# A change to a kernel

A Trainium2 kernel in raw Bass. Each change is traced through the code before it is run; then its result is given, and at the end why.

## The inputs

From the reference program:

~~~python
D_MODEL = 1024
BATCH = 1
SEQ = 1024
DEPTH = 1
HEAD_DIM = 64
N_ATT_HEADS = 6
N_KV_GROUPS = 2
ATT_WIDTH = N_ATT_HEADS * HEAD_DIM
KV_WIDTH = N_KV_GROUPS * HEAD_DIM
N_IDX_HEADS = 8
IDX_DIM = 32
TOPK_MAX = 256
Q_BLOCK = 128
CONV_CHANNELS = 384
SHORT_CONV_K = 3
N_CROSS_HEADS = 4
CROSS_WIDTH = N_CROSS_HEADS * HEAD_DIM
MEM_LEN = 256
N_BRANCHES = 3
D_FF = 2816
FFN_CONV_K = 3
ROPE_THETA = 500000.0
ROPE_FRACTION = 4
NORM_EPS = 1e-6
PROJ_SIZES = (ATT_WIDTH, KV_WIDTH, KV_WIDTH, N_IDX_HEADS * IDX_DIM, IDX_DIM, N_IDX_HEADS,
              3 * CONV_CHANNELS, CROSS_WIDTH, N_BRANCHES * D_MODEL)
PROJ_WIDTH = sum(PROJ_SIZES)
N_MIXERS = 2
N_MEM = 256
MEM_HEADS = 4
MEM_HD = 64
SB_HEADS = 12
SB_HD = 64
SB_BLOCK = 128
HG_HEADS = 6
HG_DK = 128
HG_DV = 128
HG_CHUNK = 64
D_FF_2 = 4 * D_MODEL
D_MIX = SB_HEADS * SB_HD + MEM_HEADS * MEM_HD
SB_PROJ = 3 * SB_HEADS * SB_HD + MEM_HEADS * MEM_HD
N_LAYERS_A = (DEPTH + N_MIXERS - 1) // N_MIXERS
LN_EPS = 1e-5
def setup_inputs(seed=0):
    out = dict(first_inputs(seed))
    for name, value in second_inputs(seed + 1).items():
        if name != "x":
            out[name + "_2"] = value
    return out
def setup_inputs(seed=0):
    import zlib
    import numpy as np
    out = dict(_drawn_inputs(seed))
    spreads = {}
    factors = {'b_gate': 8.0, 'g_mem': 8.0, 'g_ffn': 4.074, 'g_final': 2.702, 'ln_ffn_b_2': 2.782}
    for name, (base, spread) in spreads.items():
        noise = np.random.default_rng([zlib.crc32(name.encode()), seed]).standard_normal(out[name].shape)
        drawn = base * np.exp(spread * noise) if base else spread * noise
        out[name] = __import__('jax').numpy.asarray(drawn.astype(out[name].dtype))
    for name, factor in factors.items():
        out[name] = (out[name] * factor).astype(out[name].dtype)
    return out
~~~

## The kernel

This version passes the check below. Parts that the changes do not touch are left out, as marked.

~~~python
from contextlib import ExitStack
import numpy as np
import concourse.bass as bass
from concourse import mybir
F32 = mybir.dt.float32
F32R = mybir.dt.float32r
ACT = mybir.ActivationFunctionType
ALU = mybir.AluOpType
AX = mybir.AxisListType
P = 128
S = 1024
D = 1024
KB = D // P
TB = S // P
MEM = 256
# ... lines 16 to 24 left out
EPS_RMS, EPS_LN = 1e-6, 1e-5
ALPHA = 2.0 ** 0.25
SCALE = HD ** -0.5
# ... lines 28 to 78 left out
    first, last = DSA_X0[s - 2] - 1, DSA_X0[s - 1] - 2
    return first + (last - first) * j // (REP - 1)
LOGITS_AT = {}
for _n in range(REP * DSA_LEAD, REP * DSA_STEPS):
    LOGITS_AT.setdefault(logits_at(_n // REP, _n % REP), []).append(_n)
# ... lines 84 to 90 stand in the diff
    return [(r + a * half, r + (1 - a) * half, half) for r in range(0, rows, step) for a in range(2)]
# ... lines 92 to 132 left out
def cols(h):
    return slice(0, S) if h is None else slice(512 * h, 512 * h + 512)
# ... lines 135 to 137 left out
def squares_before(norm, k=0, h=None):
    return sum(len(pieces(n)) for n in range(1, norm)) + (place(norm, k, h) if k else 0)
def added_before(norm, k=0, h=None):
    return (sum(1 <= p[0] < KB - 2 for n in range(1, norm) for p in pieces(n))
            + (sum(1 <= p[0] < KB - 2 for p in pieces(norm)[:place(norm, k, h)]) if k else 0))
def summed_before(norm, k=0, h=None):
    return added_before(norm, k, h) - added_before(3)
def halves_before(norm, k=0):
# ... lines 146 to 160 left out
def build(nc, io, out):
    with ExitStack() as ctx:
        base = (nc.sbuf_base + 31) // 32 * 32
        def at(name, shape, dtype, kib):
            return nc.alloc_sbuf_tensor_at(name, shape, dtype, offset=base + int(kib * 1024))
        def sem(name):
            return ctx.enter_context(nc.semaphore(name))
        def pair(name):
            return [sem(f"{name}{s}") for s in range(2)]
        raw = at("raw", [P, RAW, D], F32, 0)
        w_hi = at("w_hi", [P, 2, D], F32R, 8)
        w_lo = at("w_lo", [P, 2, D], F32R, 16)
        a_hi = at("a_hi", [P, KB, S], F32R, 24)
# ... lines 174 to 180 stand in the diff
        zero = at("zero", [P, 8], F32, 111.75)
# ... lines 182 to 191 left out
        x_squares = at("x_squares", [P, KB, 512], F32, Y0 + 74)
        mem_squares = at("mem_squares", [P, KB, MEM], F32, Y0 + 90)
        m_hi = at("m_hi", [P, KB, MEM], F32R, Y0 + 74)
        m_lo = at("m_lo", [P, KB, MEM], F32R, Y0 + 82)
# ... lines 196 to 198 left out
        km_f = at("km_f", [P, 2, MEM], F32, Y0 + 94)
        vm_f = at("vm_f", [P, 2, MEM], F32, Y0 + 96)
        vm_t = at("vm_t", [P, 2, MEM], F32, Y0 + 90)
        m_in = at("m_in", [P, KB, MEM], F32, Y0 + 98)
# ... lines 203 to 216 left out
        x_res = at("x_res", [P, KB, S], F32, Y0)
# ... lines 218 to 241 left out
        t3_lo, t3_low_end = at("t3_lo", [P, 3, 512], F32R, Y0 + 32), at("t3_low_end", [P, 512], F32R, 105)
# ... lines 243 to 253 stand in the diff
        std, rstd = tiny[:, 32:40], tiny[:, 40:48]
        best = tiny[:, 48:96].rearrange("p (b e) -> p b e", e=8)
        taps_act, taps_dve = tiny[:, 96:96 + 6 * FG], tiny[:, 128:128 + 6 * FG]
        wi_f = tiny[:, 160:160 + TB * IDX_H].rearrange("p (i h) -> p i h", h=IDX_H)
        dense = ctx.enter_context(nc.psum_tensor("dense", [P, 2, S], F32))
        side = ctx.enter_context(nc.psum_tensor("side", [P, 2, S], F32))
# ... lines 260 to 264 left out
        x_loaded = [[sem(f"x_loaded{h}{c}") for c in range(4)] for h in range(2)]
# ... lines 266 to 279 stand in the diff
        y2_low = sem("y2_split_by_pool")
# ... lines 281 to 388 left out
        def _(sp):
            sp.dma_start(small[:, :], io["small"]).then_inc(consts_in, 16)
            for name in tuple(MATRICES)[:2]:
                sp.dma_start(mats[name][:, :], io[name]).then_inc(consts_in, 16)
# ... lines 393 to 398 left out
            for name in tuple(MATRICES)[2:]:
                sp.dma_start(mats[name][:, :], io[name]).then_inc(tables_in, 16)
# ... lines 401 to 410 left out
            for h in range(2):
                for k in range(KB):
                    sp.wait_ge(shifted, KB * (2 + h) + k + 1)
                    sp.dma_start(out[:, k, cols(h)], x_res[:, k, cols(h)]).then_inc(out_stored, 16)
# ... lines 415 to 417 left out
        def _(pool):
            def split(t, r, loads):
                pool.wait_ge(weights_loaded[r], loads)
                pool.tensor_tensor(w_hi[:, r % 2, :], raw[:, r, :], zero[:, 0:1].broadcast_to([P, D]), ALU.add).then_inc(weights_rounded, 1)
# ... lines 422 to 497 left out
            def pair_pieces(f):
# ... lines 499 to 507 left out
                pool.tensor_tensor(f_sum[:, :], w21, w22, ALU.add).then_inc(w_combined, 1)
# ... lines 509 to 546 left out
            def weight_pieces(i, c):
# ... lines 548 to 556 left out
                pool.tensor_tensor(w_sum, w21, w22, ALU.add).then_inc(w_combined, 1)
# ... lines 558 to 570 left out
            def weight_group(i):
# ... lines 572 to 584 left out
                for n in range(1, KB // 2):
# ... lines 586 to 589 left out
                    pool.tensor_tensor(w_hi[:, r, :], raw[:, r, :], zero[:, 0:1].broadcast_to([P, D]), ALU.add).then_inc(weights_rounded, 1)
# ... lines 591 to 598 left out
        def _(pe):
# ... lines 600 to 647 left out
            def first_two(t, u, ready, sums=None, spread=None, sums_at=2, spread_at=6, lag=4):
# ... lines 649 to 664 left out
                for m in range(2):
                    for b in range(KB):
                        if m == 0:
# ... lines 668 to 705 stand in the diff
                    pe.wait_ge(weights_split, t + m + 1)
# ... lines 707 to 712 left out
                half_product(t + 1, half_bank(norm, KB - 1, 1), a_hi, a_lo, 1, 0, KB, KB).then_inc(tile_done, 1)
# ... lines 714 to 724 stand in the diff
            for t in range(T_KI, T_MEM):
# ... lines 726 to 730 left out
                if t == 2:
# ... lines 732 to 736 left out
                    pe.wait_ge(mem_scaled, KB)
                    emptied(pe, T_KI)
                    for b in range(TB):
                        last = pe.matmul(side[:, 0, b * IDX_H:b * IDX_H + IDX_H], T[:, 0, b * P:b * P + P],
                                         small[:, SMALL["pick_wi"]:SMALL["pick_wi"] + IDX_H], start=True, stop=True,
                                         skip_group_check=True)
                    last.then_inc(wi_turned, 1)
            def memory_block(t, b):
# ... lines 745 to 748 left out
                last = product(t % 2, halves(dense, t % 2, MEM if own else S), m_hi if own else a_hi, m_lo if own else a_lo,
# ... lines 750 to 1064 left out
            def scores(n):
# ... lines 1066 to 1078 left out
                pe.matmul(z, qs_lo[:, s, q], ks[:, s, k], start=False, stop=True, skip_group_check=True).then_inc(z_ready, 1)
# ... lines 1080 to 1088 left out
            def values(u):
# ... lines 1090 to 1099 left out
                pe.matmul(o, sv[:, head % 3, kb, :], wt_lo[:, u % 2, c0:512], start=False, stop=group_end(u) is not None,
                          skip_group_check=True).then_inc(pv_done, 1)
# ... lines 1102 to 1226 left out
        def _(act):
            met_n = [0]
            def square(norm, k, h, u):
# ... lines 1230 to 1232 left out
                act.activation(T[:, k % 2 if k else 3, cols(h)], x_res[:, k, cols(h)], ACT.Square).then_inc(squares, 1)
            def round_first(t):
                act.wait_ge(tile_done, t - 1)
                act.wait_ge(weights_loaded[t % RAW], 16 * (t // RAW) + 16)
# ... lines 1237 to 1250 stand in the diff
            def normed_high(k, h):
                act.wait_ge(scaled, KB * (2 + h) + k + 1)
                act.activation(a_hi[:, k, cols(h)], normed(k, h), ACT.Copy).then_inc(parts["h2"][0], 1)
            def shift(norm, k, h, bias, which):
                act.wait_ge(scaled, KB * (2 * norm + h) + k + 1)
                act.activation(x_res[:, k, cols(h)], third(k)[:, cols(h)], ACT.Identity, bias=par(bias, k)).then_inc(shifted, 1)
                if which is not None:
                    act.drain()
                    act.activation(a_hi[:, k, cols(h)], x_res[:, k, cols(h)], ACT.Copy).then_inc(parts[which][0], 1)
            act.wait_ge(consts_in, CONSTS)
            def square_input(k, h):
                act.wait_ge(x_loaded[h][k // 2], 16)
                act.activation(x_squares[:, k, :] if h else T[:, k // 2, cols(k % 2)], x_in[:, k, cols(h)], ACT.Square
                               ).then_inc(x_squared, 1)
            for k in range(KB):
                square_input(k, 0)
# ... lines 1267 to 1279 stand in the diff
            for k in range(KB):
                act.activation(mem_squares[:, k, :], m_in[:, k, :], ACT.Square).then_inc(mem_squared, 1)
            def swap_rows(t):
                act.drain()
                for to, at_row, rows in swaps(t):
                    act.dma_start(T[to:to + rows, 3 - t % 2, :], T[at_row:at_row + rows, t % 2, :]).then_inc(swapped[t % 2], 16)
# ... lines 1286 to 1296 left out
            for t in range(T_KI, T_MEM):
# ... lines 1298 to 1300 left out
                act.activation(T[:, t % 2, :], dense[:, t % 2, :], ACT.Copy).then_inc(sums_free[t % 2], 1)
# ... lines 1302 to 1309 stand in the diff
                    swap_rows(t)
                if 2 <= t < T_K + 2:
                    stack_high(t - 2)
            def memory_copy(t, u, n, qc):
                act.wait_ge(tile_done, t + 1)
                dst, width = (km_f[:, n, :], MEM) if n < 2 else (vm_t[:, n - 2, :], MEM) if n < 4 else (qc[:, n - 4, :], S)
# ... lines 1316 to 1329 left out
            def second_exponentials(n):
# ... lines 1331 to 1333 left out
                for q in range(4):
                    e = 4 * (n % 2) + q
                    last = act.activation(T[:, n % 2, q * MEM:q * MEM + MEM], side[:, 0, q * MEM:q * MEM + MEM],
                                          ACT.Exp, bias=neg_max[:, e:e + 1], scale=SCALE,
                                          accum_out=row_sum[:, e:e + 1])
# ... lines 1339 to 1395 left out
            def round_queries(s):
# ... lines 1397 to 1399 left out
                act.activation(qq[group_rows(g), s % DSA_QUERIES, :, :], q_f[group_rows(g), :, i * P:i * P + P], ACT.Copy,
                               scale=-SCALE).then_inc(q_high, 1)
# ... lines 1402 to 1432 left out
            def exponentials(n):
                e = n % 8
                act.wait_ge(d_least, n + 1)
                act.activation(strip_of(n), strip_of(n), ACT.Exp, bias=row_least[:, e:e + 1], scale=-1.0,
                               accum_out=row_sum[:, e:e + 1]).then_inc(d_exp, 1)
# ... lines 1438 to 1466 left out
            for j in range(KB):
# ... lines 1468 to 1471 left out
                if j in (KB // 2 - 2, KB - 2):
                    half = slice(0, KB // 2) if j < KB // 2 else slice(KB // 2, KB)
                    act.dma_start(x_res[:, half, :], io["x_t"][:, half, :]).then_inc(x_back, 16)
            for k in range(KB - 2):
                square(1, k, None, T_WO)
# ... lines 1477 to 1483 stand in the diff
                if k == 3:
                    round_first(T_FF + 1)
                if k == 4:
# ... lines 1487 to 1493 stand in the diff
                for c in range(2):
# ... lines 1495 to 1498 left out
                    act.activation(T[:, slot, :], dense[:, t % 2, :], ACT.Copy, scale=tap(f, c, 0)).then_inc(tap_ready, 1)
# ... lines 1500 to 1534 left out
            def gate_tap(f, h):
# ... lines 1536 to 1538 left out
                act.activation(T[:, 2, cols(h)], T[:, 0, cols(h)], ACT.Copy, scale=tap(f, 0, 0)).then_inc(tap_ready, 1)
            def value_tap(f, h):
                act.wait_ge(product_ready, f)
                if h:
                    act.wait_ge(quad_taken, 3 * (f - FF_PLAIN) + 2)
                    act.activation(T[:, 3, cols(1)], T[:, 1, cols(1)], ACT.Copy, scale=tap(f, 1, 0)).then_inc(tap_ready, 1)
# ... lines 1545 to 1602 left out
            memory_copy(T_KV2, U_KV2, 0, None)
# ... lines 1604 to 1611 stand in the diff
            memory_copy(T_KV2 + 2, U_KV2 + 2, 2, None)
            for h in range(2):
                for k in range(KB):
                    high(2, k, h, x_res[:, k, :], "x2")
# ... lines 1616 to 1620 left out
            act.dma_start(spill_x, x_res[:, :, :]).then_inc(x_spilled, 16)
            def take_q(p, half, heads=range(2)):
# ... lines 1623 to 1627 left out
                for e in heads:
                    if 2 * p + e >= 3:
                        act.wait_ge(z_ready, HEAD_STEPS * (2 * p + e - 2))
                    for d in range(2):
                        last = act.activation(qs_hi[HD * d:HD * d + HD, (2 * p + e) % 3, x], src[HD * e:HD * e + HD, :], ACT.Copy,
                                              scale=SCALE)
# ... lines 1634 to 1666 left out
            for n in range(STICK_STEPS + PV_LAG + 1):
# ... lines 1668 to 1672 left out
                if n == STICK_STEPS:
                    act.dma_start(x_res[:, 0:2, :], spill_x[:, 0:2, :]).then_inc(x_returned[0], 16)
                    act.dma_start(x_res[:, 2:KB, :], spill_x[:, 2:KB, :]).then_inc(x_returned[1], 16)
# ... lines 1676 to 1710 left out
                square(3, k, None, U_OUT2)
# ... lines 1712 to 1718 stand in the diff
                if k == 3:
                    round_first(T_FF2 + 1)
                if k == 4:
# ... lines 1722 to 1728 stand in the diff
                for f in range(FG):
# ... lines 1730 to 1805 left out
            for k in range(KB // 2, KB):
# ... lines 1807 to 1813 stand in the diff
                if k == 2:
# ... lines 1815 to 1822 stand in the diff
            act.wait_ge(out_stored, 2 * KB * 16)
            meet(act, "act", met_n)
        @block.vector
        def _(dve):
            met_n = [0]
            def add_square(norm, k, h):
# ... lines 1829 to 1832 left out
                dve.tensor_tensor(T[:, 3, c], T[:, 3, c], T[:, k % 2, c], ALU.add).then_inc(added, 1)
            def add_residual(norm, k, h, u):
# ... lines 1835 to 1838 left out
                if k > 1:
# ... lines 1840 to 1866 stand in the diff
                dve.reciprocal(rstd[:, b], std[:, b]).then_inc(rstd_ready, 1)
            def scale_part(norm, k, h, src, dst, gain, used=None):
                c = cols(h)
                if k == 0:
                    dve.wait_ge(spread_ready, 2 * norm + h + 1)
                if used is not None and k >= 3:
                    dve.wait_ge(used, k - 2 + KB * h)
                dve.scalar_tensor_tensor(dst[:, c], src[:, c], par(gain, k), side[:, 0 if norm >= 3 else 1, c], ALU.mult, ALU.mult
                                         ).then_inc(scaled, 1)
            def low_part(k, h, src, which):
                c = cols(h)
# ... lines 1878 to 1884 stand in the diff
                if k >= 3:
                    dve.wait_ge(shifted, KB * (2 * (norm - 3) + h) + k - 2)
                scale_part(norm, k, h, x_res[:, k, :], third(k), gain)
# ... lines 1888 to 1890 left out
            def scale_input(k, h):
# ... lines 1892 to 1905 stand in the diff
                scale_input(k, 1)
                if k:
                    low_part(k - 1, 1, x_in[:, k - 1, :], "h")
# ... lines 1909 to 1925 stand in the diff
                                         ).then_inc(mem_scaled, 1)
# ... lines 1927 to 1930 left out
            def rotate(t, dst, rows=P):
                tab, r, c, other = 0 if t < T_K else 2, slice(0, rows), t % 2, 3 - t % 2
                dve.wait_ge(swapped[c], 16 * sum(len(swaps(u)) for u in range(c, t + 1, 2)))
                dve.tensor_tensor(T[r, other, :], T[r, other, :], rope_tab[r, tab + 1, :], ALU.mult)
                dve.tensor_tensor(dst, T[r, c, :], rope_tab[r, tab, :], ALU.mult)
                dve.drain()
                return dve.tensor_tensor(dst, dst, T[r, other, :], ALU.add)
# ... lines 1938 to 1950 left out
            dve.tensor_copy(tiny[:, 160:160 + TB * IDX_H], side[:, 0, 0:TB * IDX_H])
# ... lines 1952 to 1960 left out
            for n in range(IDX_STEPS):
# ... lines 1962 to 1965 left out
                if h == 0:
                    dve.tensor_scalar(sc, T[:, n % 2, 0:w], wi_f[:, i, h:h + 1], None, ALU.mult).then_inc(rel_used, 1)
# ... lines 1968 to 1974 left out
                dve.tensor_tensor(score[:, e - P:e], score[:, e - P:e], mats["causal_q"][:, :],
                                  ALU.add if i >= TOPK // P else ALU.subtract)
# ... lines 1977 to 2005 left out
            def memory_max(n):
# ... lines 2007 to 2010 left out
                dve.tensor_scalar(neg_max[:, e:e + 4], row_max[:, e:e + 4], -SCALE, None, ALU.mult).then_inc(lg_max, 1)
# ... lines 2012 to 2086 left out
            def gate_blocks(i):
                for j in range(2):
# ... lines 2089 to 2095 left out
                    dve.tensor_tensor(g1, dense[:, (t + 3) % 2, :], g1, ALU.mult).then_inc(sums_free[(t + 3) % 2], 1)
                    dve.wait_ge(tile_done, i * 8 + (t + 4))
                    dve.tensor_tensor(g2, side[:, j, :], g2, ALU.mult).then_inc(branch_free[j], 1)
                    dve.drain()
                    dve.tensor_tensor(g1, g1, g2, ALU.add).then_inc(part_ready, 1)
# ... lines 2101 to 2103 left out
            def mask(n):
# ... lines 2105 to 2113 left out
                dve.tensor_tensor_reduce(out=strip_of(n), in0=side[:, n % 2, 0:P * (i + 1)], in1=sc, scale=1.0, scalar=-TAKEN,
                                         op0=ALU.add, op1=ALU.min, accum_out=row_least[:, e:e + 1]).then_inc(d_least, 1)
            def normalise(n):
# ... lines 2117 to 2120 left out
                dve.tensor_scalar(strip_of(n), strip_of(n), inv_sum[:, e:e + 1], None, ALU.mult).then_inc(d_probs, 1)
# ... lines 2122 to 2151 left out
            def evict_half(norm, k, h, u, add):
                c = cols(h)
                if h is None:
                    add(k, c, dense[:, u % 2, :]).then_inc(sums_free[u % 2], 1)
# ... lines 2156 to 2158 left out
                add(k, c, half_bank(norm, k, h)).then_inc(half_evicted if h == 0 else sums_free[u % 2], 1)
            def add_out(k, h):
# ... lines 2161 to 2164 left out
                evict_half(1, k, h, T_WO + k, lambda k, c, src: dve.tensor_tensor(x_res[:, k, c], x_res[:, k, c], src, ALU.add))
# ... lines 2166 to 2172 left out
            def scale_normed(k, h):
                if k == 0:
                    dve.wait_ge(spread_ready, 2 + h + 1)
                dve.scalar_tensor_tensor(normed(k, h), x_res[:, k, cols(h)], par("g_ffn", k), side[:, 1, cols(h)], ALU.mult, ALU.mult
                                         ).then_inc(scaled, 1)
            def normed_low(k, h):
# ... lines 2179 to 2185 stand in the diff
                scale_normed(k, 0)
                if k:
# ... lines 2188 to 2194 stand in the diff
                scale_normed(k, 1)
# ... lines 2196 to 2198 left out
            def down(i, t0, u0, per, n0, behind=None, scale=1.0, tiles=KB):
                for n in range(tiles):
# ... lines 2201 to 2205 left out
                    if scale == 1.0:
                        dve.tensor_tensor(x_res[:, n, :], x_res[:, n, :], dense[:, u % 2, :], ALU.add
                                          ).then_inc(sums_free[u % 2], 1)
                    else:
                        dve.scalar_tensor_tensor(x_res[:, n, :], x_res[:, n, :], scale, dense[:, u % 2, :], ALU.mult, ALU.add
# ... lines 2211 to 2213 left out
            def plain_taps(f, branches=range(2)):
                for c in branches:
                    u, slot = up_at(f) + c, 2 * (f % 2) + c
                    dve.wait_ge(tap_ready, 2 * f + c + 1)
                    for d in (1, 2):
                        last = dve.scalar_tensor_tensor(T[:, slot, d:S], dense[:, u % 2, 0:S - d], tap(f, c, d), T[:, slot, d:S],
                                                        ALU.mult, ALU.add)
# ... lines 2221 to 2224 left out
            def inner_product(f, g, v):
                dve.wait_ge(acted, f + 1)
                dve.tensor_tensor(g, g, v, ALU.mult).then_inc(product_ready, 1)
# ... lines 2228 to 2230 left out
            def take_down(g, n):
# ... lines 2232 to 2236 left out
                dve.tensor_tensor(x_res[:, n, :], x_res[:, n, :], dense[:, u % 2, :], ALU.add).then_inc(sums_free[u % 2], 1)
            def pair_heads(f):
# ... lines 2239 to 2242 left out
                dve.tensor_tensor(T[:, 0, 0:512], quad_bank(1), part_copies[:, 0, :], ALU.add).then_inc(quad_taken, 1)
# ... lines 2244 to 2250 left out
                dve.tensor_tensor(T[:, 1, 512:S], own, part_copies[:, 2, :], ALU.add).then_inc(quad_taken, 1)
                dve.wait_ge(piece_done, 6 * k + 6)
                dve.tensor_tensor(T[:, 0, 512:S], quad_bank(2), part_copies[:, 1, :], ALU.add).then_inc(quad_taken, 1)
# ... lines 2254 to 2325 left out
            for n in range(KB):
                take_down(DOWNS - 1, n)
# ... lines 2328 to 2335 stand in the diff
                    scale_part(2, k, h, x_res[:, k, :], x_res[:, k, :], "g_final")
                    if k:
                        low_part(k - 1, h, x_res[:, k - 1, :], "x2")
                low_part(KB - 1, h, x_res[:, KB - 1, :], "x2")
            def take_q(p, half, heads=range(2)):
                src, x = project_bank(p, 0, half), slice(512 * half, 512 * half + 512)
                dve.wait_ge(q_rounded, 2 * p + half + 1)
                for e in heads:
                    r, s = slice(HD * e, HD * e + HD), (2 * p + e) % 3
                    for d in range(2):
                        last = dve.scalar_tensor_tensor(qs_lo[HD * d:HD * d + HD, s, x], src[r, :], SCALE,
                                                        qs_hi[r, s, x].bitcast(F32), ALU.mult, ALU.subtract)
# ... lines 2348 to 2382 left out
            for n in range(STICK_STEPS + PV_LAG + 1):
                e = n - PV_LAG - 1
                if e >= 0 and group_end(e) is not None:
                    head, th = group_end(e) // 2, group_end(e) % 2
                    dve.wait_ge(low_ready, group_end(e) + 1)
                    dve.tensor_tensor(y2_f[HD * (head % 2):HD * (head % 2) + HD, head // 2, 512 * th:512 * th + 512],
                                      out_bank(th)[0:HD, :], out_low[:, th, :], ALU.add).then_inc(y_copied, 1)
                if n < STICK_STEPS:
# ... lines 2391 to 2395 left out
                    dve.tensor_tensor_scan(strip[:, 0:width][:, ::-1], strip[:, 0:width][:, ::-1],
                                           zero[:, 0:1].broadcast_to([P, width]), before[:, 0:1] if kind == 2 else 1.0,
                                           ALU.mult, ALU.add).then_inc(scanned, 1)
# ... lines 2399 to 2420 left out
            def add_mixed(k, h):
# ... lines 2422 to 2425 left out
                evict_half(3, k, h, U_OUT2 + k, lambda k, c, src: dve.scalar_tensor_tensor(
                    x_res[:, k, c], x_res[:, k, c], ALPHA, src, ALU.mult, ALU.add))
# ... lines 2428 to 2432 left out
                    add_square(3, k - 1, None)
# ... lines 2434 to 2440 stand in the diff
                centre(3, k, 0)
            add_mixed(KB - 2, 1)
            for k in range(KB):
# ... lines 2444 to 2446 left out
                if k:
# ... lines 2448 to 2454 stand in the diff
            centre(3, 1, 1)
            for k in range(KB):
# ... lines 2457 to 2459 left out
                if k:
                    low_part(k - 1, 1, x_res[:, k - 1, :], "x3")
            low_part(KB - 1, 1, x_res[:, KB - 1, :], "x3")
            quads = [x_res[:, 4 * n:4 * n + 4, cols(h)] for n in range(2) for h in range(2)]
# ... lines 2464 to 2491 left out
            def sevenths(i, behind=None):
                for c in range(2):
                    pair = c - 2 + SEVENTHS
                    dve.wait_ge(parts["hidden2"][1], i * 8 + (4 * c - 4))
                    for n, (f, half) in enumerate(QUADS):
# ... lines 2497 to 2505 left out
                        dve.scalar_tensor_tensor(place, place, 0.0, place, ALU.max, ALU.mult).then_inc(squared, 1)
# ... lines 2507 to 2511 left out
            def squared_relu(i):
                for f in range(FG):
# ... lines 2514 to 2519 left out
                    dve.tensor_tensor(T[:, f, :], dense[:, u % 2, :], T[:, f, :], ALU.mult).then_inc(squared, 1)
# ... lines 2521 to 2534 left out
            def add_down(k, h):
# ... lines 2536 to 2538 left out
                evict_half(4, k, h, U_LAST + k, lambda k, c, src: dve.tensor_tensor(x_res[:, k, c], x_res[:, k, c], src, ALU.add))
# ... lines 2540 to 2542 left out
            for k in range(KB // 2, KB):
                add_down(k, 0)
# ... lines 2545 to 2551 stand in the diff
            add_down(KB // 2 + 1, 1)
# ... lines 2553 to 2557 left out
            for k in range(KB):
                scale_centred(4, k, 0, "ln2_g")
                if k == 1:
                    add_down(KB - 1, 1)
# ... lines 2562 to 2568 stand in the diff
                centre(4, k, 1)
# ... lines 2570 to 2574 left out
def blocks_of(w, rows, cols):
    return np.stack([w[r][:, cols] for r in rows], axis=1)
def pack(x):
    tiles = np.zeros((TILES, P, KB, P), np.float32)
    n = [0]
    def put(*parts):
        at = 0
        for w, rows, cols in parts:
            b = blocks_of(w, rows, cols)
            tiles[n[0], :, at:at + b.shape[1], :b.shape[2]] = b
            at += b.shape[1]
# ... lines 2586 to 2588 left out
    full = rows(*range(KB))
    w = x["w_in"][0]
    off = np.cumsum([0, 384, 128, 128, 256, 32, 8, CONV, CONV, CONV, 256])
    o_q, o_k, o_v, o_qi, o_ki, _, o_bg, o_cg, o_u, o_qc, o_gate = off
    def cols(o, j=0):
        return slice(o + P * j, o + P * j + P)
# ... lines 2595 to 2620 left out
    for f in range(FB):
        assert n[0] == up_at(f)
        put((x["w_up"][0], full, cols(0, f)))
        put((x["w_up"][0], full, cols(FF, f)))
# ... lines 2625 to 2627 left out
    for j in range(4):
        put((x["w_mem_kv_2"][0], full, cols(0, j)))
    w = x["w_in_sb_2"][0]
    o_k, o_v, o_qc = SB_H * HD, 2 * SB_H * HD, 3 * SB_H * HD
    for j in range(2):
        put((w, full, cols(o_qc, j)))
    for j in range(SB_H // 2):
        for o in (0, o_k, o_v):
            put((w, full, cols(o, j)))
    for j in range(KB):
        put((x["w_out_2"][0], full, cols(0, j)))
    for f0 in range(0, FB2, FG):
        group = range(f0, f0 + FG)
        for f in group:
            put((x["w_up_2"][0], full, cols(0, f)))
        for j in range(0, KB, 2):
            put((x["w_down_2"][0], rows(*group), cols(0, j)), (x["w_down_2"][0], rows(*group), cols(0, j + 1)))
    assert n[0] == TILES
# ... lines 2646 to 2652 stand in the diff
    for n, half in ((0, 4), (2, 8)):
        freq = np.float32(500000.0) ** (-np.arange(half, dtype=np.float32) / np.float32(half))
        ang = np.arange(S, dtype=np.float32)[:, None] * freq.astype(np.float32)[None, :]
        d = r % (8 * half)
        on = d < 2 * half
        tab[:, n] = np.where(on[:, None], np.cos(ang).T[d % half], 1.0)
        tab[:, n + 1] = np.where(on[:, None], np.where(d < half, -1.0, 1.0)[:, None] * np.sin(ang).T[d % half], 0.0)
    c = {k: np.ascontiguousarray(v, np.float32) for k, v in c.items()}
    c["rope_tab"] = tab
    return c
def small_params(x):
    s = np.zeros((P, SMALL_N), np.float32)
    def put(name, a):
        s[:, SMALL[name]:SMALL[name] + a.shape[1]] = a
    def by_block(v):
        return v.reshape(-1, P).T
    for name, src in (("g_mix", "g_mix"), ("g_mem", "g_mem"), ("g_ffn", "g_ffn"), ("ln1_g", "ln_mix_g_2"),
                      ("ln1_b", "ln_mix_b_2"), ("ln2_g", "ln_ffn_g_2"), ("ln2_b", "ln_ffn_b_2")):
# ... lines 2671 to 2693 left out
~~~

## The check

Each version is built for the chip and then run in the instruction-level simulator with its race detector on. The run must end, and the outputs must be finite and agree with the reference within bounds. A version can fail by a data race, a semaphore race, a deadlock, NaN or inf, wrong values, a read of memory that it has not written, or a refusal by the build. The simulator fills memory that was never written with NaN and refuses most reads of bytes that still belong to an earlier tile. The race detector takes semaphore waits and drains, with what follows from them, as order. Queue order serves between TensorE's matmuls and transposes, except in the row-tile case below; on another engine it does not order a compute instruction's write after an earlier compute instruction's read, whatever the distance. It also counts as data races, when nothing orders them, two engines on one PSUM bank and 32-partition quadrant, reads included; two matmuls from different row tiles of one tiling mode into one bank and quadrant; and two Pool instructions in which different Q7 cores both read or both write the same 16 partitions, the cores being counted from each operand's start partition. A wait on an engine's compute instruction covers its earlier compute instructions. Most reads of SBUF or PSUM bytes last written under another tensor's name are refused, padding included.

## Change 1, to the kernel above

~~~diff
--- before.py
+++ after.py
@@ -84,7 +84,7 @@
 QUERIES_AT = {logits_at(s - 1, 0): s for s in range(DSA_QUERIES, DSA_STEPS)}
 IDX_S = S - TOPK
 STACK = 3 * IDX_D
-MATRICES = {"ident": 104, "ones": 104.5, "causal_q": 107, "strict_q": 107.5}
+MATRICES = {"ident": 104, "mean": 104.5, "causal_q": 107, "strict_q": 107.5}
 BEFORE_INDEX = 4
 def swaps(t):
     step, half, rows = (HD, HD // 8, P) if t >= T_K else (IDX_D, IDX_D // 8, IDX_D if t == T_KI else P)
@@ -174,7 +174,7 @@
         a_lo = at("a_lo", [P, KB, S], F32R, 56)
         T = at("T", [P, 4, S], F32, 88)
         mats = {name: at(name, [P, P], F32, kib) for name, kib in MATRICES.items()}
-        ident, ones = mats["ident"], mats["ones"]
+        ident, mean = mats["ident"], mats["mean"]
         small = at("small", [P, SMALL_N], F32, 109.5)
         tiny = at("tiny", [P, 256], F32, 110.75)
         bias_now = tiny[:, 224:225]
@@ -243,11 +243,15 @@
         t1, t2 = (at(f"t{n}", [P, 4, 512], F32, Y0 + kib) for n, kib in ((1, 78), (2, 94)))
         t3, t3_end, t4 = at("t3", [P, 3, 512], F32, Y0 + 32), at("t3_end", [P, 512], F32, 105), at("t4", [P, 4, S], F32, 56)
         QUADS = ((0, 0), (1, 1), (0, 1), (1, 0))
+        def own_squares(h):
+            return side[:, 0, 512 * h:512 * h + 4]
+        def own_means(h):
+            return side[:, 0, 512 * h + 4:512 * h + 8]
         def low_half(q):
             return slice(0, 512) if q % 2 == 0 else slice(512, 1024)
         def par(name, k=0):
             return small[:, SMALL[name] + k:SMALL[name] + k + 1]
-        own_sum, own_total, own_square = tiny[:, 232:240], tiny[:, 240:248], tiny[:, 248:256]
+        own_var, own_mean, own_square = tiny[:, 232:240], tiny[:, 240:248], tiny[:, 248:256]
         row_max, neg_max = tiny[:, 0:8], tiny[:, 8:16]
         row_least = neg_max
         row_sum, inv_sum = tiny[:, 16:24], tiny[:, 24:32]
@@ -266,14 +270,14 @@
         mem_loaded, mem2_loaded = sem("mem_loaded"), sem("mem2_loaded")
         met = {e: sem(f"met_{e}") for e in ("pe", "act", "dve")}
         squares, added, summed = sem("squares_ready"), sem("squares_added"), sem("residuals_summed")
-        x_squared, mem_squared, mem_sum, mem_own = sem("x_squared"), sem("mem_squared"), sem("mem_sum"), sem("mem_own_sums")
-        mem_std, mem_diag, mem_spread, mem_scaled = sem("mem_std"), sem("mem_diagonals"), sem("mem_spread"), sem("mem_scaled")
+        x_squared, x_paired, mem_squared, mem_sum = sem("x_squared"), sem("x_squares_paired"), sem("mem_squared"), sem("mem_sum")
+        mem_std, mem_rstd, mem_spread, mem_scaled = sem("mem_std"), sem("mem_inverse_std"), sem("mem_spread"), sem("mem_scaled")
         half_tile, half_evicted = sem("half_tile_done"), sem("half_tile_evicted")
         sum_ready, own_ready = sem("sum_ready"), sem("own_sums_ready")
         std_ready, rstd_ready = sem("std_ready"), sem("inverse_std_ready")
-        diag_ready, spread_ready = sem("diagonals_ready"), sem("spread_ready")
+        spread_ready = sem("spread_ready")
         scaled, shifted = sem("scaled_ready"), sem("shifted_ready")
-        centred, mean_ready = sem("centred_ready"), sem("mean_ready")
+        centred, mean_ready, mean_spread = sem("centred_ready"), sem("mean_ready"), sem("mean_spread")
         parts = {n: (sem(n + "_rounded"), sem(n + "_split")) for n in (
             "h", "mem", "ym", "yc", "ya", "merged", "h2", "hidden", "x2", "mem2", "y2", "x3", "hidden2")}
         yc_ready = sem("conv_out_ready")
@@ -668,38 +672,50 @@
                             pe.wait_ge(ready, KB + b + 1)
                         last = half_product(t + m, dense[:, (u + m) % 2, cols(1)], a_hi, a_lo, 1, b, b + 1, KB)
                     last.then_inc(tile_done, 1)
-            def sum_part(src, c, at, start, stop):
-                return pe.matmul(side[:, at, c], ones[:, :], src[:, c], start=start, stop=stop)
+            def mean_part(src, h, start, stop):
+                return pe.matmul(side[:, 1, cols(h)], mean[:, :], src[:, cols(h)], start=start, stop=stop)
+            def own_part(to, src, start, stop):
+                for n in range(to.shape[-1]):
+                    last = pe.matmul(to[:, n:n + 1], src[:, P * n:P * n + P], mean[:, 0:1], start=start and n == 0, stop=stop,
+                                     skip_group_check=True)
+                return last
+            def spread_columns(to, values):
+                for n in range(values.shape[-1]):
+                    last = pe.matmul(to[:, P * n:P * n + P], values[:, n:n + 1].broadcast_to([P, P]), ident[:, :], start=True,
+                                     stop=True, skip_group_check=True)
+                return last
             def spread(norm, h):
-                pe.wait_ge(diag_ready, 2 * norm + h + 1)
-                pe.matmul(side[:, 0 if norm >= 3 else 1, cols(h)], ones[:, :], T[:, 2, cols(h)], start=True, stop=True
-                          ).then_inc(spread_ready, 1)
+                pe.wait_ge(rstd_ready, 2 * norm + h + 1)
+                spread_columns(side[:, 0 if norm >= 3 else 1, cols(h)], rstd[:, 4 * h:4 * h + 4]).then_inc(spread_ready, 1)
             def first_sums(h):
-                for k in range(KB):
-                    pe.wait_ge(x_squared, KB * h + k + 1)
-                    src = x_squares[:, k, :] if h else T[:, k // 2, cols(k % 2)]
-                    last = pe.matmul(side[:, 0, cols(h)], ones[:, :], src, start=k == 0, stop=k == KB - 1)
+                terms = KB if h else KB // 2
+                for k in range(terms):
+                    pe.wait_ge(x_squared, KB * h + k + 1) if h else pe.wait_ge(x_paired, k + 1)
+                    last = own_part(own_squares(h), x_squares[:, k, :] if h else T[:, k, cols(0)], k == 0, k == terms - 1)
                 last.then_inc(sum_ready, 1)
             def square_sums(norm, h):
                 pe.wait_ge(added, added_before(norm, KB - 3, h) + 1)
-                sum_part(T[:, 3, :], cols(h), 0, True, False)
+                own_part(own_squares(h), T[:, 3, cols(h)], True, False)
                 for k in (KB - 2, KB - 1):
                     pe.wait_ge(squares, squares_before(norm, k, h) + 1)
-                    last = sum_part(T[:, k % 2, :], cols(h), 0, False, k == KB - 1)
+                    last = own_part(own_squares(h), T[:, k % 2, cols(h)], False, k == KB - 1)
                 last.then_inc(sum_ready, 1)
             def moments(norm, h, u):
                 pe.wait_ge(summed, summed_before(norm, KB - 3, h) + 1)
-                sum_part(T[:, 2, :], cols(h), 1, True, False)
+                mean_part(T[:, 2, :], h, True, False)
+                own_part(own_means(h), T[:, 2, cols(h)], True, False)
                 pe.wait_ge(added, added_before(norm, KB - 3, h) + 1)
-                sum_part(T[:, 3, :], cols(h), 0, True, False)
+                own_part(own_squares(h), T[:, 3, cols(h)], False, False)
                 out_evicted(pe, norm, u, KB - 2, h)
-                sum_part(x_res[:, KB - 2, :], cols(h), 1, False, False)
+                mean_part(x_res[:, KB - 2, :], h, False, False)
+                own_part(own_means(h), x_res[:, KB - 2, cols(h)], False, False)
                 pe.wait_ge(squares, squares_before(norm, KB - 2, h) + 1)
-                sum_part(T[:, (KB - 2) % 2, :], cols(h), 0, False, False)
+                own_part(own_squares(h), T[:, (KB - 2) % 2, cols(h)], False, False)
                 out_evicted(pe, norm, u, KB - 1, h)
-                sum_part(x_res[:, KB - 1, :], cols(h), 1, False, True).then_inc(mean_ready, 1)
+                own_part(own_means(h), x_res[:, KB - 1, cols(h)], False, True).then_inc(mean_ready, 1)
                 pe.wait_ge(squares, squares_before(norm, KB - 1, h) + 1)
-                sum_part(T[:, (KB - 1) % 2, :], cols(h), 0, False, True).then_inc(sum_ready, 1)
+                own_part(own_squares(h), T[:, (KB - 1) % 2, cols(h)], False, True).then_inc(sum_ready, 1)
+                mean_part(x_res[:, KB - 1, :], h, False, True).then_inc(mean_spread, 1)
             def last_two(norm, t, u, sums):
                 for m in range(2):
                     pe.wait_ge(sums_free[(u + m) % 2], (u + m) // 2)
@@ -714,11 +730,11 @@
             def memory_squares():
                 for k in range(KB):
                     pe.wait_ge(mem_squared, k + 1)
-                    last = pe.matmul(side[:, 0, 0:MEM], ones[:, :], mem_squares[:, k, :], start=k == 0, stop=k == KB - 1)
+                    last = own_part(side[:, 0, 0:2], mem_squares[:, k, :], k == 0, k == KB - 1)
                 last.then_inc(mem_sum, 1)
             def memory_spread():
-                pe.wait_ge(mem_diag, 1)
-                pe.matmul(side[:, 1, 0:MEM], ones[:, :], T[:, 2, 0:MEM], start=True, stop=True).then_inc(mem_spread, 1)
+                pe.wait_ge(mem_rstd, 1)
+                spread_columns(side[:, 1, 0:MEM], rstd[:, 0:2]).then_inc(mem_spread, 1)
             pe.wait_ge(consts_in, CONSTS)
             first_sums(0)
             spread(0, 0)
@@ -1237,14 +1253,11 @@
                 act.activation(w_hi[:, t % 2, :], raw[:, t % RAW, :], ACT.Copy).then_inc(weights_rounded, 1)
             def root(norm, h):
                 b, eps = slice(4 * h, 4 * h + 4), EPS_LN if norm >= 3 else EPS_RMS
-                act.wait_ge(own_ready, 2 * norm + h + 1)
-                act.activation(std[:, b], own_sum[:, b], ACT.Sqrt, bias=eps, scale=1.0 / D).then_inc(std_ready, 1)
-            def diagonal(norm, h):
-                act.wait_ge(rstd_ready, 2 * norm + h + 1)
-                for n in range(4):
-                    q, e = slice(512 * h + P * n, 512 * h + P * n + P), 4 * h + n
-                    last = act.activation(T[:, 2, q], ident[:, :], ACT.Copy, scale=rstd[:, e:e + 1])
-                last.then_inc(diag_ready, 1)
+                if norm >= 3:
+                    act.wait_ge(own_ready, 2 * (norm - 3) + h + 1)
+                else:
+                    act.wait_ge(sum_ready, 2 * norm + h + 1)
+                act.activation(std[:, b], own_var[:, b] if norm >= 3 else own_squares(h), ACT.Sqrt, bias=eps).then_inc(std_ready, 1)
             def high(norm, k, h, src, which):
                 act.wait_ge(scaled, KB * (2 * norm + h) + k + 1)
                 act.activation(a_hi[:, k, cols(h)], src[:, cols(h)], ACT.Copy).then_inc(parts[which][0], 1)
@@ -1267,13 +1280,11 @@
             for k in range(2):
                 square_input(k, 1)
             root(0, 0)
-            diagonal(0, 0)
             for k in range(KB):
                 if k < KB - 2:
                     square_input(k + 2, 1)
                 high(0, k, 0, x_in[:, k, :], "h")
             root(0, 1)
-            diagonal(0, 1)
             for k in range(KB):
                 high(0, k, 1, x_in[:, k, :], "h")
             act.wait_ge(mem_loaded, 16)
@@ -1302,8 +1313,8 @@
                 if t < T_V and t != 1:
                     swap_rows(t)
                 if t == 1:
-                    act.wait_ge(mem_own, 1)
-                    act.activation(std[:, 0:2], own_sum[:, 0:2], ACT.Sqrt, bias=EPS_RMS, scale=1.0 / D).then_inc(mem_std, 1)
+                    act.wait_ge(mem_sum, 1)
+                    act.activation(std[:, 0:2], side[:, 0, 0:2], ACT.Sqrt, bias=EPS_RMS).then_inc(mem_std, 1)
                     for k in range(KB):
                         act.wait_ge(mem_scaled, k + 1)
                         act.activation(m_hi[:, k, :], m_in[:, k, :], ACT.Copy).then_inc(parts["mem"][0], 1)
@@ -1477,7 +1488,6 @@
             square(1, KB - 2, 0, T_WO)
             square(1, KB - 1, 0, T_WO)
             root(1, 0)
-            diagonal(1, 0)
             round_first(T_FF)
             square(1, KB - 2, 1, T_WO)
             for k in range(KB):
@@ -1487,7 +1497,6 @@
                     square(1, KB - 1, 1, T_WO)
                 normed_high(k, 0)
             root(1, 1)
-            diagonal(1, 1)
             for k in range(KB):
                 normed_high(k, 1)
             def plain_gated(f):
@@ -1604,8 +1613,6 @@
             round_weights(2)
             root(2, 0)
             root(2, 1)
-            for h in range(2):
-                diagonal(2, h)
             act.preload_act_table_set("exp_and_others")
             memory_copy(T_KV2 + 1, U_KV2 + 1, 1, None)
             round_weights(3)
@@ -1712,7 +1719,6 @@
             square(3, KB - 2, 0, U_OUT2)
             square(3, KB - 1, 0, U_OUT2)
             root(3, 0)
-            diagonal(3, 0)
             round_first(T_FF2)
             square(3, KB - 2, 1, U_OUT2)
             for k in range(KB):
@@ -1722,7 +1728,6 @@
                     square(3, KB - 1, 1, U_OUT2)
                 shift(3, k, 0, "ln1_b", "x3")
             root(3, 1)
-            diagonal(3, 1)
             for k in range(KB):
                 shift(3, k, 1, "ln1_b", "x3")
             def squared_relu(i):
@@ -1807,7 +1812,6 @@
                 square(4, k, 0, U_LAST)
             square(4, KB // 2, 1, U_LAST)
             root(4, 0)
-            diagonal(4, 0)
             square(4, KB // 2 + 1, 1, U_LAST)
             square(4, KB // 2 + 2, 1, U_LAST)
             for k in range(KB):
@@ -1815,8 +1819,6 @@
                     square(4, KB - 1, 1, U_LAST)
                 if k == 4:
                     root(4, 1)
-                if k == 5:
-                    diagonal(4, 1)
                 shift(4, k, 0, "ln2_b", None)
             for k in range(KB):
                 shift(4, k, 1, "ln2_b", None)
@@ -1840,27 +1842,17 @@
                     dve.wait_ge(summed, summed_before(norm, k, h))
                 dve.tensor_tensor(T[:, 2, c], x_res[:, 0, c] if k == 1 else T[:, 2, c], x_res[:, k, c], ALU.add
                                   ).then_inc(summed, 1)
-            def own_sums(norm, h):
+            def own_variance(norm, h):
                 b = slice(4 * h, 4 * h + 4)
-                def diagonals(at, total):
-                    for n in range(4):
-                        q, e = slice(512 * h + P * n, 512 * h + P * n + P), 4 * h + n
-                        last = dve.tensor_tensor_reduce(out=T[:, 2, q], in0=side[:, at, q], in1=ident[:, :], scale=1.0,
-                                                        scalar=0.0, op0=ALU.mult, op1=ALU.add, accum_out=total[:, e:e + 1])
-                    return last
-                if norm >= 3:
-                    dve.wait_ge(mean_ready, 2 * (norm - 3) + h + 1)
-                    diagonals(1, own_total)
-                    dve.drain()
-                    dve.scalar_tensor_tensor(own_square[:, b], own_total[:, b], 1.0 / D, own_total[:, b], ALU.mult, ALU.mult)
+                dve.wait_ge(mean_ready, 2 * (norm - 3) + h + 1)
+                dve.tensor_copy(own_mean[:, b], own_means(h))
+                dve.drain()
+                dve.tensor_tensor(own_square[:, b], own_means(h), own_mean[:, b], ALU.mult)
+                dve.drain()
                 dve.wait_ge(sum_ready, 2 * norm + h + 1)
-                last = diagonals(0, own_sum)
-                if norm >= 3:
-                    dve.drain()
-                    dve.tensor_tensor(own_sum[:, b], own_sum[:, b], own_square[:, b], ALU.subtract)
-                    dve.drain()
-                    last = dve.tensor_scalar(own_sum[:, b], own_sum[:, b], 0.0, None, ALU.max)
-                last.then_inc(own_ready, 1)
+                dve.tensor_tensor(own_var[:, b], own_squares(h), own_square[:, b], ALU.subtract)
+                dve.drain()
+                dve.tensor_scalar(own_var[:, b], own_var[:, b], 0.0, None, ALU.max).then_inc(own_ready, 1)
             def inverse_roots(norm, h):
                 b = slice(4 * h, 4 * h + 4)
                 dve.wait_ge(std_ready, 2 * norm + h + 1)
@@ -1878,7 +1870,9 @@
                 low((a_hi[:, k, c], a_lo[:, k, c]), k, src[:, c], which, KB * h + k + 1)
             def centre(norm, k, h):
                 c = cols(h)
-                dve.scalar_tensor_tensor(x_res[:, k, c], side[:, 1, c], -1.0 / D, x_res[:, k, c], ALU.mult, ALU.add
+                if k == 0:
+                    dve.wait_ge(mean_spread, 2 * (norm - 3) + h + 1)
+                dve.scalar_tensor_tensor(x_res[:, k, c], side[:, 1, c], -1.0, x_res[:, k, c], ALU.mult, ALU.add
                                          ).then_inc(centred, 1)
             def scale_centred(norm, k, h, gain):
                 dve.wait_ge(centred, KB * (2 * (norm - 3) + h) + k + 1)
@@ -1892,14 +1886,14 @@
                 dve.wait_ge(x_loaded[h][k // 2], 16)
                 scale_part(0, k, h, x_in[:, k, :], x_in[:, k, :], "g_mix")
             dve.wait_ge(consts_in, CONSTS)
-            own_sums(0, 0)
+            for k in range(KB // 2):
+                dve.wait_ge(x_squared, 2 * k + 2)
+                dve.tensor_tensor(T[:, k, cols(0)], T[:, k, cols(0)], T[:, k, cols(1)], ALU.add).then_inc(x_paired, 1)
             inverse_roots(0, 0)
             for k in range(KB):
                 scale_input(k, 0)
                 if k:
                     low_part(k - 1, 0, x_in[:, k - 1, :], "h")
-                if k == 5:
-                    own_sums(0, 1)
             low_part(KB - 1, 0, x_in[:, KB - 1, :], "h")
             inverse_roots(0, 1)
             for k in range(KB):
@@ -1909,17 +1903,8 @@
             low_part(KB - 1, 1, x_in[:, KB - 1, :], "h")
             dve.wait_ge(mem_loaded, 16)
             dve.wait_ge(mem_sum, 1)
-            for n in range(2):
-                q = slice(P * n, P * n + P)
-                last = dve.tensor_tensor_reduce(out=T[:, 2, q], in0=side[:, 0, q], in1=ident[:, :], scale=1.0, scalar=0.0,
-                                                op0=ALU.mult, op1=ALU.add, accum_out=own_sum[:, n:n + 1])
-            last.then_inc(mem_own, 1)
             dve.wait_ge(mem_std, 1)
-            dve.reciprocal(rstd[:, 0:2], std[:, 0:2])
-            dve.drain()
-            for n in range(2):
-                last = dve.tensor_scalar(T[:, 2, P * n:P * n + P], ident[:, :], rstd[:, n:n + 1], None, ALU.mult)
-            last.then_inc(mem_diag, 1)
+            dve.reciprocal(rstd[:, 0:2], std[:, 0:2]).then_inc(mem_rstd, 1)
             dve.wait_ge(mem_spread, 1)
             for k in range(KB):
                 dve.scalar_tensor_tensor(m_in[:, k, :], m_in[:, k, :], par("g_mem", k), side[:, 1, 0:MEM], ALU.mult, ALU.mult
@@ -2179,7 +2164,6 @@
                 dve.wait_ge(parts["h2"][0], KB * h + k + 1)
                 dve.tensor_tensor(a_lo[:, k, cols(h)], normed(k, h), a_hi[:, k, cols(h)].bitcast(F32), ALU.subtract
                                   ).then_inc(parts["h2"][1], 1)
-            own_sums(1, 0)
             inverse_roots(1, 0)
             add_out(KB - 2, 1)
             for k in range(KB):
@@ -2188,7 +2172,6 @@
                     normed_low(k - 1, 0)
                 if k == 3:
                     add_out(KB - 1, 1)
-            own_sums(1, 1)
             normed_low(KB - 1, 0)
             inverse_roots(1, 1)
             for k in range(KB):
@@ -2328,8 +2311,6 @@
                 if 1 < n < KB - 1:
                     add_square(2, n - 1, None)
             for h in range(2):
-                own_sums(2, h)
-            for h in range(2):
                 inverse_roots(2, h)
             for h in range(2):
                 for k in range(KB):
@@ -2434,7 +2415,7 @@
             add_mixed(KB - 2, 0)
             add_square(3, KB - 3, None)
             add_mixed(KB - 1, 0)
-            own_sums(3, 0)
+            own_variance(3, 0)
             centre(3, 0, 0)
             inverse_roots(3, 0)
             for k in range(1, 6):
@@ -2448,7 +2429,7 @@
                     low_part(k - 1, 0, x_res[:, k - 1, :], "x3")
                 if k == 3:
                     add_mixed(KB - 1, 1)
-            own_sums(3, 1)
+            own_variance(3, 1)
             low_part(KB - 1, 0, x_res[:, KB - 1, :], "x3")
             inverse_roots(3, 1)
             centre(3, 0, 1)
@@ -2545,7 +2526,7 @@
                 if k < KB - 1:
                     add_square(4, k - 1, 0 if k > KB // 2 else None)
             add_down(KB // 2, 1)
-            own_sums(4, 0)
+            own_variance(4, 0)
             centre(4, 0, 0)
             inverse_roots(4, 0)
             centre(4, 1, 0)
@@ -2562,7 +2543,7 @@
                 if k < 3:
                     centre(4, k + 5, 0)
                 if k == 3:
-                    own_sums(4, 1)
+                    own_variance(4, 1)
                 if k == 4:
                     inverse_roots(4, 1)
             for k in range(6):
@@ -2646,7 +2627,7 @@
     return tiles.reshape(TILES, P, D)
 def constants():
     r = np.arange(P)
-    c = {"ident": np.eye(P), "ones": np.ones((P, P))}
+    c = {"ident": np.eye(P), "mean": np.full((P, P), 1.0 / D)}
     c["causal_q"] = np.where(r[None, :] <= r[:, None], 0.0, NEG)
     c["strict_q"] = np.where(r[None, :] < r[:, None], 0.0, NEG)
     tab = np.zeros((P, 4, S), np.float32)
~~~

### Trace

1. Hunks in order.
- `MATRICES`, `mats`, `constants`: "ones" becomes "mean", filled with 1/D, same place at 104.5 KiB.
- `own_squares(h)` is `side[:, 0, 512h:512h+4]`, `own_means(h)` the next four columns. `tiny[:, 232:248]` is renamed.
- Semaphores: `x_paired`, `mem_rstd`, `mean_spread` added; `mem_own`, `mem_diag`, `diag_ready` removed.
- PE: `own_part` (N=1 matmuls), `spread_columns` (broadcast stationary operand), `mean_part`; `first_sums`, `square_sums`, `moments` and the memory pair rewritten.
- ACT: `root` reads PSUM directly for norms 0 to 2; `diagonal` removed everywhere; the memory root reads `side[:, 0, 0:2]`.
- DVE: `own_sums` becomes `own_variance`, norms 3 and 4 only; `centre` waits on `mean_spread`; a pairing loop on `T`; the memory block shortened.

2. Banks. `side` is [P, 2, 1024] fp32, 2 KiB per 512 columns. Name them A0, A1 for `side[:, 0, cols(h)]` and B0, B1 for `side[:, 1, cols(h)]`. `own_squares(h)` and `own_means(h)` share bank Ah. `mean_part` writes Bh. `spread` writes Bh for norms below 3 and Ah for norms 3 and 4. Each N=1 matmul has M=128, so all four quadrants are written.

3. Written-bits in `own_part`. `start=start and n == 0`: only column 0 clears. The Trainium skill, "PSUM — Partial Sum Buffer", states that the first flag clears the bits of the whole bank and that an unflagged matmul overwrites where the bit is clear. In `first_sums(0)`, k=0: n=0 clears A0, n=1..3 overwrite; k=1..3 accumulate. In `moments`, `own_part(own_means(h), ..., True, False)` clears Ah, then `own_squares` with `False` finds columns 0..3 clear and overwrites. The start in `mean_part` clears only Bh. The sums come out right.

4. Values. `out[t, 0] = sum_p src[p, t] / D`, so column n holds the mean for tokens 128n.. of the half, matching the dropped `scale=1.0 / D`. `spread_columns`: `out[m, j] = sum_k values[k] * ident[k, j] = values[j]`, the same spread as before. `centre` uses -1.0 on a mean. `own_var` is mean of squares minus mean squared. The arithmetic agrees with the old form.

5. Is A-bank access in `moments` ordered against DVE? PE order at the end, for norm 3, h=0:
- `own_part(own_means(h), x_res[:, KB - 1, cols(h)], False, True).then_inc(mean_ready, 1)` brings `mean_ready` to 1.
- `pe.wait_ge(squares, squares_before(norm, KB - 1, h) + 1)`.
- `own_part(own_squares(h), T[:, (KB - 1) % 2, cols(h)], False, True).then_inc(sum_ready, 1)`: four matmuls into A0 columns 0..3, bringing `sum_ready` to 7.

DVE in `own_variance(3, 0)`:
- `dve.wait_ge(mean_ready, 2 * (norm - 3) + h + 1)`, value 1.
- `dve.tensor_copy(own_mean[:, b], own_means(h))` reads A0 columns 4..7.
- drain, then `dve.tensor_tensor(own_square[:, b], own_means(h), own_mean[:, b], ALU.mult)` reads A0 columns 4..7 again.
- drain, and only then `dve.wait_ge(sum_ready, 7)`.

6. Does anything put the four last matmuls before the DVE reads? `mean_ready` is raised by a matmul issued earlier than those four, so the wait covers only what precedes it. The DVE code just before is `add_mixed(KB - 1, 0)`, which evicts the half tile that `out_evicted(pe, norm, u, KB - 1, h)` in `moments` waits for. PE passes that wait before both final `own_part` calls, so no wait in `add_mixed` can be on `sum_ready` at 7 without a cycle. The matmuls are not ordered before the reads.

7. Does anything put the DVE reads before those matmuls? PE's only wait in between is on `squares`, raised by ACT's `square(3, KB - 1, 0, U_OUT2)`. That ACT instruction stands before `root(3, 0)`, the first ACT line that waits on `own_ready`. The waits inside `square` are left out. The two DVE reads carry no increment, and the first increment after them is `own_ready`, which needs `sum_ready` at 7. So nothing PE can have observed before those matmuls comes after the reads. The old code read `side[:, 1]` after `mean_ready` and `side[:, 0]` only after `sum_ready`, in different banks; now both lie in Ah. The check counts two engines on one bank and quadrant as a race, and the same PSUM page says disjoint columns of a bank still collide. This is an unordered PE write against DVE reads of A0. It repeats for (3,1), (4,0), (4,1), with `mean_ready` at 2, 3, 4 and `sum_ready` at 8, 9, 10.

8. Earlier places, norm 0. The pairing loop: k=0 waits `x_squared` 2, k=3 waits 8; `square_input(2k)` and `(2k+1)` write `T[:, k, cols(0)]` and `cols(1)`. PE waits `x_paired` k+1, four terms. `root(0, 0)` waits `sum_ready` 1 and reads A0. `spread(0, 0)` waits `rstd_ready` 1, which follows `std_ready` 1, and writes B0. `first_sums(1)` writes A1, a different bank from the A0 that `root(0, 0)` reads. `root(0, 1)` waits 2. These close on the semaphores named.

9. Memory norm. `memory_squares` writes A0 after `mem_squared`, an ACT increment later than `root(0, 0)`, so that read is covered. ACT reads after `mem_sum` 1. DVE writes `rstd[:, 0:2]`, which PE now reads in `spread(0, 0)`; DVE waited `spread_ready` 1 in `scale_part` earlier. ACT's write of `std[:, 0:2]` follows `mem_sum`, after PE's waits on `rstd_ready`, which cover the reciprocal's read. `memory_spread` writes B0 after `mem_rstd`, a DVE increment later than the `scale_input` reads of B0. The `pick_wi` matmuls into A0 wait `mem_scaled`, which follows `mem_std`.

10. Counts. `own_ready` now rises only in norms 3 and 4: values 1..4, waits `2 * (norm - 3) + h + 1` give 1..4. `mean_spread` likewise 1..4, raised in the same order. `sum_ready` keeps two per norm. No wait is left without its increments.

11. Removed waits. `own_sums(1, h)` and `own_sums(2, h)` took `sum_ready` waits out of DVE; `inverse_roots` still waits `std_ready`, raised by `root`, which now waits `sum_ready` itself, so the chain holds. `spread(3, h)` overwrites Ah after `rstd_ready`, downstream of `own_ready`, so DVE's reads of Ah are finished.

12. Legality. Each DVE `tensor_tensor` in `own_variance` has one PSUM input; the copy into `own_mean` serves that. The `drain` lines order its same-engine reads after writes. On a zero-step fp32 stationary operand such as `values[:, n:n + 1].broadcast_to([P, P])`, and on one-column matmuls, the Trainium skill does not say whether the build accepts them; partitions still come from dim 0. This stays an open risk without support in the printed lines.

13. Weighing. The bank conflict of steps 5 to 7 is unordered on every schedule and is first met in `own_variance(3, 0)`. Norms 0 to 2 and the memory norm show no fault in the printed lines, and values and counts agree. A build refusal of the broadcast operand would come earlier but is only possible. The forecast is a data race: PE writing `own_squares(0)` against DVE reading `own_means(0)` in one PSUM bank.

Verdict before the run: it fails with a data race (chance of passing: 5 in 100).

### Result

The version failed with a data race.

~~~text
PsumBankConflict: PSUM bank conflict (core 0): DVE READ(side) and the earlier PE WRITE(side) both use PSUM bank 4, partitions 0-31, and nothing orders them: the earlier instruction is PE instruction #9441 and engine DVE is only synchronized with PE instructions through #9437.
Prior Instruction I-12392 :  PE Matmult out=[dt.float32@side_set+3:[[2048, 128], [1, 1]]] in=[dt.float32@mean_56_set:[[128, 128], [1, 1]], dt.float32@T_54_set+1408:[[4096, 128], [1, 128]]] start_tensor_calc=False stop_tensor_calc=True tile_size=(128, 128) tile_position=(0, 0)  update:S[sum_ready]++1
Current Instruction I-21787 : DVE TensorCopy wait:S[mean_ready]>=1 out=[dt.float32@tiny_60_set+240:[[256, 128], [1, 4]]] in=[dt.float32@side_set+4:[[2048, 128], [1, 4]]] 
~~~

## Trying a fix

Steps 5 to 7 found this fault. PE #9441 is the `own_squares(0)` matmul at `side` column 3 with `sum_ready`; DVE's TensorCopy at column 4 waits `mean_ready` 1, synchronized only through #9437. Both `own_means(h)` reads must follow `sum_ready`; moving that wait up covers all four calls.

~~~diff
--- before.py
+++ after.py
@@ -1846,9 +1846,9 @@
                 b = slice(4 * h, 4 * h + 4)
                 dve.wait_ge(mean_ready, 2 * (norm - 3) + h + 1)
+                dve.wait_ge(sum_ready, 2 * norm + h + 1)
                 dve.tensor_copy(own_mean[:, b], own_means(h))
                 dve.drain()
                 dve.tensor_tensor(own_square[:, b], own_means(h), own_mean[:, b], ALU.mult)
                 dve.drain()
-                dve.wait_ge(sum_ready, 2 * norm + h + 1)
                 dve.tensor_tensor(own_var[:, b], own_squares(h), own_square[:, b], ALU.subtract)
                 dve.drain()
~~~

After `sum_ready`, PE's remaining matmuls of `moments` write the other bank, and `spread` reaches Ah only after `rstd_ready`, downstream of `own_ready`. No increment lies between the old and new place of the wait, so no count changes and no cycle forms. Norms 0 to 2 ran before the message; what remains is a fault hidden in norm 3 or 4, where `own_part` now writes Ah after `summed` alone. A pass is likely. Chance of passing: 87 in 100.

The patched version passed the check.

The pass confirms that the bank conflict was the fault and that no hidden one followed in norms 3 and 4; the patched version was not run on a chip. The patch cures the fault. It gives up the overlap of the two `own_means(h)` reads with the last `own_squares(h)` matmuls, which this bank layout cannot allow. The "must" of the try is too strict: the reads could also come first, if PE waited for an increment raised after them before it issued the last `own_squares(h)` matmuls. The `mean_ready` increment and wait stay; the wait is now redundant, and so is the increment unless a left-out line waits on it. No other printed place needs mending.

## Why change 1 failed

The rule comes from the check and from the Trainium skill, "PSUM — Partial Sum Buffer": two engines on one bank and quadrant need order even at disjoint columns. Before the change the early wait was harmless, because DVE then read `side[:, 1, ...]`, another bank. On a chip, by that page, an overlap in time raises a collision error and can give the reader wrong data (not run).

The trace in hindsight. Steps 5 to 7 decided it, and they hold. Step 7 rested partly on the left-out waits of `square`, step 6 on the left-out lines of `add_mixed` and on `out_evicted`; the message confirms the missing order for the copy. The counts of step 10 are borne out by the pass. The doubt of step 12 is settled for the build and simulator: the patched version keeps the broadcast stationary operand and the one-column matmuls. That pass says nothing about the chip.

To carry over. When a change packs two matmul results that have separate ready semaphores into one PSUM bank, check that each read by another engine is ordered against every matmul into that bank and quadrant, not just against those that write the columns it reads: either the read waits for the matmul, or PE waits for the read before it issues the matmul.
